# A change to a kernel

A Trainium2 kernel in Tile. Each change is traced through the code before it is run; then its result is given, and at the end why.

## The inputs

From the reference program:

~~~python
D_MODEL = 1024
BATCH = 1
SEQ = 2048
DEPTH = 1
DEC_BATCH = 1
DEC_SEQ = 32
PAST_LEN = 2048
CHUNK = 64
D_MIX = D_MODEL
N_HEADS_ATTN = 8
HEAD_DIM = 64
D_ATTN = N_HEADS_ATTN * HEAD_DIM
D_CONV = D_MIX - D_ATTN
CONV_WIDTH = 3
D_FF = 2816
FFN_CONV_WIDTH = 3
Q_BLOCK = 128
ALPHA = (2 * DEPTH) ** 0.25
BETA = (8 * DEPTH) ** -0.25
LN_EPS = 1e-5
D_IN = 3 * D_ATTN + N_HEADS_ATTN + 3 * D_CONV
SPLITS = [D_ATTN, 2 * D_ATTN, 3 * D_ATTN, 3 * D_ATTN + N_HEADS_ATTN,
          3 * D_ATTN + N_HEADS_ATTN + D_CONV, 3 * D_ATTN + N_HEADS_ATTN + 2 * D_CONV]
kernel_name = "fox_shortconv_convffn_deepnorm_stream_step"
_first_inputs = setup_inputs
_narrow_inputs = setup_inputs
~~~

The reference program's inputs, by name, type and shape:

~~~text
x_prompt: float32 [1, 2048, 1024]
x_sample: float32 [1, 32, 1024]
cache_k: float32 [1, 1, 2048, 8, 64]
cache_v: float32 [1, 1, 2048, 8, 64]
cache_logf: float32 [1, 1, 2048, 8]
state_mix_conv: float32 [1, 1, 2, 512]
state_ffn_conv: float32 [1, 1, 2, 2816]
w_in: float32 [1, 1024, 3080]
b_f: float32 [1, 8]
conv_w: float32 [1, 3, 512]
conv_b: float32 [1, 512]
w_out: float32 [1, 1024, 1024]
ln1_g: float32 [1, 1024]
ln1_b: float32 [1, 1024]
w_up: float32 [1, 1024, 5632]
ffn_conv_w: float32 [1, 3, 2816]
ffn_conv_b: float32 [1, 2816]
w_down: float32 [1, 2816, 1024]
ln2_g: float32 [1, 1024]
ln2_b: float32 [1, 1024]
~~~

## The kernel

This version passes the check below. Parts that the changes do not touch are left out, as marked.

~~~python
from contextlib import ExitStack
import concourse.bass as bass
import concourse.tile as tile
from concourse import mybir
from concourse._compat import with_exitstack
F32 = mybir.dt.float32
F32R = mybir.dt.float32r
BF16 = mybir.dt.bfloat16
AF = mybir.ActivationFunctionType
ALU = mybir.AluOpType
AX = mybir.AxisListType
PSUM = bass.MemoryType.PSUM
DRAM = bass.MemoryType.DRAM
T = 2048
TS = 32
DM = 1024
KD = 8
H = 8
NG = 4
# ... lines 20 to 25 stand in the diff
    return GT + TS if j == 0 else GT
def wide(g):
    return 528 if g == 0 else 512
class Stores:
    def __init__(self, dma):
        self.dma = dma
        self.waiting = []
    def __call__(self, out, in_):
        self.waiting.append((out, in_))
# ... lines 35 to 38 left out
    def take(self, other):
        self.waiting += other.waiting
        other.waiting = []
class Kernel:
# ... lines 43 to 48 left out
    def dma(self, out, in_, eng=None):
        plain = lambda a: a.bitcast(F32) if a.dtype == F32R else a
        (eng or self.nc.sync).dma_start(plain(out), plain(in_))
    def hi(self, out, in_, eng):
# ... lines 53 to 55 left out
        elif eng == "act":
            nc.scalar.copy(out, in_)
        else:
            nc.vector.tensor_copy(out, in_)
    def lo(self, out, in_, hi):
        self.nc.vector.tensor_tensor(out=out, in0=in_, in1=hi.bitcast(F32), op=ALU.subtract)
    def three(self, out, sh, sl, mh, ml, start, stop, **kw):
        mm = self.nc.tensor.matmul
        mm(out, sh, mh, start=start, stop=False, **kw)
        mm(out, sh, ml, start=False, stop=False, **kw)
        mm(out, sl, mh, start=False, stop=stop, **kw)
# ... lines 67 to 90 left out
    def scratch(self, dp):
        t = lambda n, s, d=F32: dp.tile(s, d, name=n)
        self.KS = [t(f"ks{c}", [H, 132, GT]) for c in range(NG)]
        self.VS = [[t(f"vs{c}_{q}", [4, 128, 4, 128]) for q in range(2)] for c in range(NG)]
        self.QH = [t(f"qh{c}", [512, width(c)]) for c in range(NG)]
        self.QL = [t(f"ql{c}", [512, width(c)]) for c in range(NG)]
        self.KSs = [t(f"kss{c}", [H, 132, GT if c < 4 else TS]) for c in range(5)]
        self.VSn = [t(f"vsn{q}", [TS, 4, 128]) for q in range(2)]
        self.MX = [t(f"mx{j}", [4, 128, KD, 128], F32) for j in range(NG)]
        self.MXs = t("mxs", [128, KD, TS], F32)
        self.AX = [t(f"ax{n}", [128, DM], F32) for n in range(16)]
# ... lines 102 to 108 stand in the diff
        for k in range(KD):
            if wide and k >= 2:
                if k % 3 == 2:
                    big = wide.tile([128, 2176], F32, tag="p", bufs=5, name="xw")
                r = big[:, n * ((k + 1) % 3):n * ((k + 1) % 3) + n]
# ... lines 114 to 119 left out
            self.lo(b, r, a)
            self.x.append((a, b))
    def pieces(self, wp):
# ... lines 123 to 125 left out
        self.order = (m(2, 0) + [v0] + m(3, 1) + [v1] + m(4, 5, 8)) * NG + m(6, 7, 9) * NG
        self.wp = wp
        for t, n, b in (("wr", 1056, 2), ("wh", 1152, 3), ("wl", 1152, 3), ("pad", 112, 1)):
            wp.tile([128, n], F32 if t in ("wr", "pad") else F32R, tag=t, bufs=b, name="at" + t)
# ... lines 130 to 132 left out
    def fetch(self, upto):
        wp = self.wp
        for s in range(len(self.halves), min(upto, 2 * len(self.order))):
            src, w = self.order[s // 2]
            cuts = [slice(0, 4)] if s else [slice(0, 1), slice(1, 2), slice(2, 4)]
            r = wp.tile([128, 4, 264], F32, tag="wr", bufs=2, name="wr")[:, :, :w]
            a, b = (wp.tile([128, 1152], F32R, tag=t, bufs=3, name=t)[:, :4 * w].rearrange("p (k c) -> p k c", k=4)
                    for t in ("wh", "wl"))
# ... lines 141 to 150 left out
    def ahead(self):
# ... lines 152 to 154 left out
    def fetch_out(self, upto, tiles=None):
# ... lines 156 to 160 left out
                a, b = (self.wp.tile([128, 1152], F32R, tag=t, bufs=3, name=t)[:, :DM] for t in ("wh", "wl"))
# ... lines 162 to 165 left out
    def product(self, j, w, half, acc):
        sl = slice(128 * half, 128 * half + 128)
        out = []
        for c0, c1 in ([(0, GT)] if j else [(0, 272), (272, 544)]):
            ps = acc()[:, :c1 - c0]
            for k in range(KD):
                (wh, wl), (xh, xl) = w[k], self.x[k]
                self.three(ps, wh[:, sl], wl[:, sl], xh[:, c0:c1], xl[:, c0:c1], k == 0, k == KD - 1)
                if k % 2 and k < KD - 1:
                    yield 1.3 * (c1 - c0) / GT
            out.append((ps, slice(c0, c1)))
        return out
    def outputs(self, banks):
        out = []
        for ps, c in banks:
# ... lines 181 to 186 left out
    def qkv(self, j, pools, acc):
# ... lines 188 to 190 left out
        st = self.stores
# ... lines 192 to 290 left out
        for s in range(6):
            w = self.weights()
            half, what = divmod(s, 3)
            if what < 2:
                for e in range(2):
                    banks = yield from self.product(j, w, e, acc)
# ... lines 297 to 310 left out
    def conv(self, j, half, pools, acc):
# ... lines 312 to 316 left out
        ys = []
        st = self.stores
        for e in range(2):
# ... lines 320 to 327 left out
            banks = yield from self.product(j, w, 0, acc)
# ... lines 329 to 332 left out
            banks = yield from self.product(j, w, 1, acc)
# ... lines 334 to 341 left out
            wd = GT if j else GT + TS + 2
# ... lines 343 to 350 left out
        for e in range(2):
            i, y = 2 * half + e, ys[e]
            st.flush()
            banks = yield from self.product(j, w, e, acc)
# ... lines 355 to 363 left out
        rows, nt = lf.shape[:2]
# ... lines 365 to 368 left out
    def sums(self, ps, s, shift):
        rows, _, nt = s.shape[:3]
        n = ps.shape[1]
        order = [(0, 0)] + [(x, t) for t in range(1, nt) for x in range(2)] + [(1, 0)]
        for m, (x, t) in enumerate(order):
            self.nc.tensor.matmul(ps[:, 128 * t:], s[:, x, t, :], self.tri[:rows, shift:shift + n - 128 * t],
                                  start=(m == 0), stop=(m == len(order) - 1))
    def rows(self, ev, st, c, dst, n):
        a = ev.tile([8, GT + TS], F32R, tag="kh", bufs=2, name="ch")[:, :n]
        b = ev.tile([8, GT + TS], F32R, tag="kl", bufs=2, name="cl")[:, :n]
        self.hi(a, c, "dve")
        self.lo(b, c, a)
        st(dst[:, 128], a)
        st(dst[:, 130], b)
# ... lines 383 to 388 left out
        st = Stores(self.dma)
# ... lines 390 to 407 left out
        st = Stores(self.dma)
# ... lines 409 to 443 left out
        nc.scalar.activation(p, p, AF.Exp, bias=neg, accum_out=tot)
        nc.vector.reciprocal(r, tot)
        nc.gpsimd.tensor_scalar(p, p, r, 1.0, op0=ALU.mult, op1=ALU.mult)
    def attend(self, j, at, mmp, ptp, op):
        nc = self.nc
        st = Stores(self.dma)
        def load(h, j=j):
            q1 = at.tile([128, GT], F32R, tag="q1", bufs=2, name="q1")
            q2 = self.q2[h % 2]
            r = slice(64 * h, 64 * h + 64)
            self.dma(q1, self.QH[j][r, :GT].unsqueeze(1).to_broadcast([64, 2, GT]))
            self.dma(q2[0:64], self.QL[j][r, :GT])
            k1, k2 = [], []
            for c in range(j + 1):
                a = at.tile([128, GT], F32R, tag="k1", bufs=5, name="k1")
                b = at.tile([66, GT], F32R, tag="k2", bufs=5, name="k2")
                self.dma(a, self.KS[c][h, 0:128])
                self.dma(b, self.KS[c][h, 0:132:2])
                k1.append(a)
                k2.append(b)
            return q1, q2, k1, k2
# ... lines 465 to 471 left out
        def scores(h, i, ins):
            q1, q2, k1, k2 = ins
            qs = slice(128 * i, 128 * i + 128)
# ... lines 475 to 478 left out
                s = mmp.tile([128, GT], F32, tag="mm", name=f"s{j}s")[:, :w]
# ... lines 480 to 485 left out
        def values(h, pair, ps, vv):
# ... lines 487 to 489 left out
            def transposed(m):
                last = m == nk // 2 - 1
# ... lines 492 to 507 left out
            for m in range(nk // 2):
                last = m == nk // 2 - 1
# ... lines 510 to 512 left out
                order = [(0, ph), (1, ph), (1, pl), (0, pl)]
                for s, (x, pp) in enumerate(order):
                    kt = 2 * m + x
                    part = last and x == 1
                    oo = o[:, 128:256] if part else o
                    cs = slice(256, 384) if part else slice(256 * x, 256 * x + 256)
# ... lines 519 to 521 left out
            t0 = at.tile([128, 256], F32, tag="ot", bufs=2, name="ot")[:64]
# ... lines 523 to 531 left out
        todo = None
        for h in range(H):
            for pair in range(2):
# ... lines 535 to 545 left out
                todo = values(h, pair, ps, vv)
        yield from todo
        self.stores.take(st)
    def attend_sample(self, qs, ev, at, mmp, ptp):
        nc = self.nc
        self.stores.flush()
        for q in qs:
# ... lines 553 to 556 left out
            for e in range(4):
                bs = slice(32 * e, 32 * e + 32)
# ... lines 559 to 566 left out
                s = mmp.tile([128, GT], F32, tag="mm", name="ss")[:, :w]
# ... lines 568 to 580 left out
            o = mmp.tile([128, 4, 128], F32, tag="mm", name="osm")
            for c in range(5):
# ... lines 583 to 592 left out
                self.lo(pl[:rows, :w], pt[:rows, :w], ph[:rows, :w])
                for b in range(nb):
                    v = ev.tile([128, 4, 128], F32R, tag="vs", bufs=2, name="vvs")[:rows]
                    if c < 4:
# ... lines 597 to 601 left out
                        self.lo(v[:, :, 64:128], f, v[:, :, 0:64])
                    else:
                        self.dma(v, self.VSn[q])
                    bs = slice(128 * b, 128 * b + 128)
                    nc.tensor.matmul(o, ph[:rows, bs], v, start=(c == 0 and b == 0), stop=False)
                    nc.tensor.matmul(o, pl[:rows, bs], v, start=False, stop=(c == 4))
                yield 4
            t0 = at.tile([128, 256], F32, tag="ot", bufs=2, name="ots")[:, :128]
            for e in range(4):
                es = slice(32 * e, 32 * e + 32)
                nc.scalar.copy(t0[es], o[es, e, :])
            t1 = at.tile([128, 256], F32, tag="os", bufs=2, name="oss")[:, :64]
            nc.vector.tensor_tensor(out=t1, in0=t0[:, 0:64], in1=t0[:, 64:128], op=ALU.add)
            pt = ptp.tile([64, 128], F32, tag="pt", name="ptx")
            nc.tensor.transpose(pt, t1, self.ident)
            t2 = at.tile([128, 256], F32, tag="ot", bufs=2, name="ox")[:64, :128]
# ... lines 618 to 632 stand in the diff
        nc.vector.tensor_scalar(v, mv[:, 1:2], EPS, None, op0=ALU.add)
        nc.scalar.sqrt(s, v)
        nc.vector.scalar_tensor_tensor(out=y, in0=y, scalar=mv[:, 0:1], in1=g[:rows], op0=ALU.subtract, op1=ALU.mult)
        nc.vector.reciprocal(r, s)
        nc.vector.tensor_scalar(e, r, r, v, op0=ALU.mult, op1=ALU.mult)
        nc.vector.tensor_scalar(e, e, -0.5, 1.5, op0=ALU.mult, op1=ALU.add)
        nc.vector.tensor_scalar(r, r, e, None, op0=ALU.mult)
        nc.vector.scalar_tensor_tensor(out=out, in0=y, scalar=r, in1=b[:rows], op0=ALU.mult, op1=ALU.add)
    def row(self, n):
        return self.rp.tile([128, 1060], F32, tag="row", bufs=6, name="row")[:, :n]
    def bank(self, pp):
        return pp.tile([128, 2, GT], F32, tag="b", bufs=4, name="b")
    def turn(self, item, ps, st):
        t, x1, rows = item
        pts = []
        for half in range(2):
            pt = ps().rearrange("p (k c) -> p k c", k=4)[:, :, :rows]
            for k in range(4):
                c = GT * half + 128 * k
                self.nc.tensor.transpose(pt[:, k, :], x1[:, c:c + 128], self.ident[:rows, :rows])
            pts.append(pt)
        xt = self.row(DM).rearrange("p (k c) -> p k c", k=KD)[:, :, :rows]
        for half, pt in enumerate(pts):
            self.nc.scalar.copy(xt[:, 4 * half:4 * half + 4], pt)
# ... lines 657 to 659 left out
        elif t < 8:
# ... lines 661 to 668 left out
    def mix(self, ra, sb, pp):
        nc = self.nc
        st = self.mst = Stores(self.dma)
        raw = lambda: ra.tile([128, DM], F32, tag="raw", bufs=3, name="m")
        def load(t, eng=None):
            rows = 128 if t < 16 else TS
            if t < 16:
                m = raw().rearrange("p (k c) -> p k c", k=KD)
                mh, ml = (ra.tile([128, KD, 128], F32R, tag=f"m{x}{t % 2}", bufs=1, name="m" + x) for x in "hl")
            else:
                m = raw().rearrange("p (k c) -> p k c", k=KD)[:, :, :rows]
                r = self.rp.tile([128, 1060], F32R, tag="row", bufs=6, name="ms")[:, :2 * KD * TS]
                r = r.rearrange("p (x k c) -> p x k c", x=2, k=KD)
                mh, ml = r[:, 0], r[:, 1]
            self.dma(m, self.MX[t // 4][t % 4] if t < 16 else self.MXs, eng)
            with self.tc.high_priority(100):
                self.hi(mh, m, "pool")
                self.lo(ml, m, mh)
            return mh, ml, pp.tile([128, DM], F32, tag="mix", bufs=3, name="mix")[:rows]
        def product(ins, half, k):
            mh, ml, ps = ins
            cs = slice(GT * half, GT * half + GT)
            self.three(ps[:, cs], mh[:, k, :], ml[:, k, :], wh[k][:, cs], wl[k][:, cs], k == 0, k == KD - 1)
        def finish(t, ps):
            rows = 128 if t < 16 else TS
            x = self.wp.tile([128, 4, 264], F32, tag="wr", bufs=2, name="x").rearrange("p a b -> p (a b)")[:rows, :DM]
            self.dma(x, self.i["xp"][128 * t:128 * t + 128] if t < 16 else self.i["xs"])
            st.flush()
            y, x1 = self.row(DM)[:rows], self.row(DM)[:rows]
            for _ in self.norm(sb, x1, y, rows, g, be, lambda cs: nc.vector.scalar_tensor_tensor(
                    out=y[:, cs], in0=x[:, cs], scalar=ALPHA, in1=ps[:, cs], op0=ALU.mult, op1=ALU.add)):
                pass
            nc.scalar.mul(y, x1, ALPHA)
            st(self.AX[t] if t < 16 else self.AXs, y)
            return t, x1, rows
        xt = lambda: pp.tile([128, GT], F32, tag="xt", bufs=2, name="pxt")
        first = {16: load(16, nc.scalar)}
        first[0] = load(0, nc.scalar)
        g = ra.tile([128, DM], F32, tag="g1", bufs=1, name="g1")
        be = ra.tile([128, DM], F32, tag="b1", bufs=1, name="b1")
        first[1] = load(1, nc.scalar)
        self.fetch_out(3)
        self.fetch_out(KD, lambda k: [ra.tile([128, DM], F32R, tag=f"wo{x}{k}", bufs=1, name="wo" + x) for x in "hl"])
        ra.tile([128, 64], F32, tag="pad", bufs=1, name="pad")
        wh, wl = zip(*self.out)
# ... lines 714 to 719 left out
        last = None
        for t in [16] + list(range(16)):
# ... lines 722 to 732 left out
            last = finish(t, ins[2])
# ... lines 734 to 737 left out
        self.fw, self.halo, self.state, self.news = t("fw", NF, 4), t("halo", NF, 2), t("state", NF, 2), t("news", NF, 2)
# ... lines 739 to 746 left out
    def split(self, w, src, hi="act"):
        self.hi(w[0], src, hi)
        self.lo(w[1], src, w[0])
    def factors(self, a, b):
        sub = lambda o, x, y: self.nc.vector.tensor_tensor(out=o, in0=x, in1=y, op=ALU.subtract)
        b11, b21, b12, b22 = a[:, 0:4], a[:, 4:8], b[:, 0:4], b[:, 4:8]
        yield "b11", b11
        yield "b21", b21
        yield "b22", b22
        sub(b11, b12, b11)
        yield "t1", b11
        sub(b12, b22, b12)
        yield "t3", b12
        sub(b22, b22, b11)
        yield "t2", b22
        sub(b21, b21, b22)
        yield "t4", b21
    LATE = ("t2", "t3", "t4")
    def pair(self, a, b, cols, st):
        for s, v in self.factors(a, b):
# ... lines 767 to 772 left out
            else:
# ... lines 774 to 776 left out
                self.lo(cols(w[:, 1]), v, cols(w[:, 0]))
    def late(self, s):
        for q in range(2):
            v = self.row(1056).rearrange("p (k c) -> p k c", k=2)
            ks = slice(2 * q, 2 * q + 2)
            self.dma(v, self.TD[s][:, ks])
# ... lines 783 to 795 stand in the diff
                if s in todo:
# ... lines 797 to 803 stand in the diff
        add = lambda o, x, y, op: nc.vector.tensor_tensor(out=o, in0=x, in1=y, op=op)
        part = lambda: self.fp.tile([128, 2, 4, 128], F32R, tag="w", bufs=self.RING, name="wp")
        raw = lambda: self.rp.tile([128, DM], F32, tag="wr", bufs=4, name="wr")
# ... lines 807 to 835 stand in the diff
            return r[:, 0:4], r[:, 4:8], a[:, 0:4], a[:, 4:8]
        def sums(g, f):
            if (g, f) not in S:
                a11, a12, a21, a22 = blocks(g, f)
                s1, s2 = (self.fp.tile([128, 4, 128], F32, tag="s", bufs=2, name="s") for _ in range(2))
                add(s1, a21, a22, ALU.add)
                add(s2, s1, a11, ALU.subtract)
                S[g, f] = s1, s2
            return S[g, f]
        def of(g, f, p):
            a11, a12, a21, a22 = blocks(g, f)
            if p == "p7":
                add(a21, a11, a21, ALU.subtract)
            if p == "p3":
                add(a12, a12, sums(g, f)[1], ALU.subtract)
            return {"p1": lambda: a11, "p2": lambda: a12, "p4": lambda: a22, "p7": lambda: a21, "p3": lambda: a12,
                    "p5": lambda: sums(g, f)[0], "p6": lambda: sums(g, f)[1]}[p]()
        def item(g, f, p):
            v = of(g, f, p)
# ... lines 855 to 862 stand in the diff
        for p, v in (("p1", a11), ("p2", a12)):
            w = as_part(self.rp.tile([128, DM], F32R, tag="wr", bufs=4, name="w" + p))
            self.split([w[:, 0], w[:, 1]], v)
            self.W[0, 0, p] = w
        yield
        w = as_part(self.rp.tile([128, 1060], F32R, tag="row", bufs=6, name="wp5"))
        low = self.row(GT).rearrange("p (a b) -> p a b", a=4)
        add(low, a21, a22, ALU.add)
        self.split([w[:, 0], w[:, 1]], low)
        self.W[0, 0, "p5"] = w
        self.held = 3
        yield
        for g in range(2):
            for f in range(NF + 1):
                todo = ["p1", "p6", "p5", "p2", "p7"] if f else ["p1", "p2", "p5", "p6", "p7"]
                if g == 0 and f == 0:
                    todo = todo[3:]
                elif f < NF:
                    while ("u", g, f) not in R:
                        yield
                    yield 1
                    item(g, f, todo.pop(0))
                if f:
# ... lines 886 to 919 stand in the diff
        while self.cost and most and self.held + self.cost <= self.RING:
            self.held += self.cost
            self.cost = next(self.made, 0)
            most -= 1
    def up(self, g, eb, pp, starts=()):
        nc = self.nc
        n = wide(g)
        cuts = [(0, 264), (264, 528)] if g == 0 else [(0, 512)]
        add = lambda o, x, y, op=ALU.add: nc.vector.tensor_tensor(out=o, in0=x, in1=y, op=op)
        starts = list(starts)
        def bank():
            ps = self.bank(pp)
            return ps[:, :, :264] if g == 0 else ps[:, 0]
        def product(ps, f, p, s, start):
            w, x = self.W.pop((g, f, p)), self.X[s][g]
            for b, (c0, c1) in enumerate(cuts):
                out = ps[:, b] if g == 0 else ps
                for k in range(4):
                    self.three(out, w[:, 0, k], w[:, 1, k], x[:, 0, k, c0:c1], x[:, 1, k, c0:c1],
                               start and k == 0, k == 3, skip_group_check=not start)
            self.held -= 1
        def parts(ps, to, h, off, samples):
            prompt = to[:, off:off + 2 * GT]
            if g:
                return [(ps.rearrange("p (q c) -> p q c", q=4),
                         prompt.rearrange("p (q h c) -> p q h c", q=4, h=2)[:, :, h])]
            return [(ps[:, :, 0:256].rearrange("p b (q c) -> p b q c", q=2),
                     prompt.rearrange("p (b q h c) -> p b q h c", b=2, q=2, h=2)[:, :, :, h]),
                    (ps[:, :, 256:264], to[:, samples + 16 * h:samples + 16 * h + 16].rearrange("p (b c) -> p b c", b=2))]
        w = 2 * GT + (TS + 2 if g == 0 else 0)
        live = {}
        def p1(f):
# ... lines 952 to 960 stand in the diff
        def p2(f):
            e = bank()
            product(e, f, "p2", "b21", True)
            with self.tc.high_priority(60):
                for s, o in parts(e, live[f][1], 0, 2, 2 * GT + 4):
                    add(o, s, o)
        def p6(f):
            a, gt = live[f][:2]
            product(a, f, "p6", "t2", False)
            with self.tc.high_priority(60):
                for s, o in parts(a, gt, 1, 2, 2 * GT + 4):
                    nc.scalar.copy(o, s)
        def p5(f):
            live[f][3] = c = bank()
            product(c, f, "p5", "t1", True)
        def p7(f):
            a, gt, val, c = live[f]
            product(a, f, "p7", "t3", False)
            with self.tc.high_priority(60):
                for s, o in parts(a, val, 1, 0, 2 * GT):
                    nc.scalar.copy(o, s)
            with self.tc.high_priority(60):
                for s, o in parts(c, val, 1, 0, 2 * GT):
                    add(o, s, o)
        def p4(f):
            a, gt, val, c = live[f]
            product(a, f, "p4", "t4", False)
            with self.tc.high_priority(60):
                for s, o in parts(a, val, 0, 0, 2 * GT):
                    nc.scalar.copy(o, s)
        def p3(f):
            a, gt, val, c = live[f]
            product(c, f, "p3", "b22", False)
# ... lines 994 to 1009 stand in the diff
            nc.scalar.activation(z, z, AF.Silu)
        def close(f):
            a, gt, val, z = live.pop(f)
# ... lines 1013 to 1019 stand in the diff
                steps.append(lambda: p1(f))
            if f:
                steps += [lambda: p4(f - 1), lambda: p3(f - 1)]
            late = f == 0
            if f < NF:
                steps += [lambda: p2(f)] if late else [lambda: p6(f)]
            if f:
                steps.append(lambda: taps(f - 1))
            if f < NF:
                steps.append(lambda: p5(f))
            if f:
                steps.append(lambda: gate(f - 1))
            if f < NF:
                steps += [lambda: p6(f)] if late else [lambda: p2(f)]
            if f:
                steps.append(lambda: close(f - 1))
            if f < NF:
                steps.append(lambda: p7(f))
            for s in steps:
# ... lines 1039 to 1045 stand in the diff
            self.dma(self.o["ffns"], self.news)
# ... lines 1047 to 1119 stand in the diff
        tc, nc = self.tc, self.nc
        with ExitStack() as top:
            cp = top.enter_context(tc.tile_pool(name="const", bufs=1))
            self.constants(cp)
            self.scratch(top.enter_context(tc.tile_pool(name="scratch", bufs=1, space=DRAM)))
            wst = ExitStack()
            wpool = lambda nm, **kw: wst.enter_context(tc.tile_pool(name=nm, **kw))
            with ExitStack() as st:
# ... lines 1128 to 1132 left out
                acon.tile([128, 48], F32, tag="pad", bufs=1, name="pad")
                ev.tile([128, 16], F32, tag="pad", bufs=1, name="pad")
# ... lines 1135 to 1143 left out
                mmp = pool("mm", 4, space=PSUM)
                ptp = pool("pt", 3, space=PSUM)
                op = pool("op", 1, space=PSUM)
                acc = lambda: mmp.tile([128, GT], F32, tag="mm", name=f"pm")
                qkv = lambda j: self.qkv(j, pools, acc)
                conv = lambda j, half: self.conv(j, half, pools, acc)
                sample = lambda q: self.attend_sample([q], ev, at, mmp, ptp)
# ... lines 1151 to 1154 left out
                merge([(114, [attend(2)]), (150, [qkv(3), together([(44, [sample(0)]), (48, [conv(3, 0)])])])])
                merge([(165, [attend(3)]), (178, [conv(0, 1), together([(44, [sample(1)]), (60, [conv(1, 1), conv(2, 1)])]), conv(3, 1)])])
# ... lines 1157 to 1165 left out
            self.W, self.made, self.held, self.cost = {}, self.left(), 0, None
            right = lambda st: lambda nm, **kw: opened(st)(nm, side="right", **kw)
            with ExitStack() as st:
                pool = right(st)
                last = self.mix(pool("mix"), pool("norm1"), opened(st)("mixp", space=PSUM))
# ... lines 1171 to 1182 stand in the diff
                self.mst.flush()
            def norms():
                self.dma(self.g2, self.i["ln2_g"].to_broadcast([128, DM]))
                self.dma(self.b2, self.i["ln2_b"].to_broadcast([128, DM]))
            lates = [lambda s=s: self.late(s) for s in self.LATE]
            self.up(0, fp, pp, lates[:1] + [self.more] + lates[1:] + [turn, norms])
            self.down(0, fp, pp)
            self.up(1, fp, pp)
            self.down(1, fp, pp)
def together(streams):
    state = [[0.0, total, iter(gens), None] for total, gens in streams]
    while state:
        s = min(state, key=lambda s: s[0] / max(s[1], 1))
        try:
            if s[3] is None:
                s[3] = next(s[2])
            cost = next(s[3])
            s[0] += cost
            yield cost
        except StopIteration:
            try:
                s[3] = next(s[2])
            except StopIteration:
                state.remove(s)
def merge(streams):
    for _ in together(streams):
        pass
def layout(a):
# ... lines 1211 to 1215 left out
    tiles = lambda m: m.reshape(KD, 128, -1).transpose(1, 0, 2)
# ... lines 1217 to 1220 left out
    mm = [two(q, 0), two(q, 1), two(k, 0), two(k, 1)]
# ... lines 1222 to 1225 left out
    state = lambda s, n: s.reshape(2, n, 128).transpose(2, 1, 0)
# ... lines 1227 to 1266 left out
def kernel(**inputs):
# ... lines 1268 to 1272 left out
    ins = {n: nc.dram_tensor(f"in_{n}", x.shape, mybir.dt.from_np(x.dtype), kind="ExternalInput").ap()
# ... lines 1274 to 1280 left out
    state = lambda m: m.reshape(1, 1, 2, -1)
# ... lines 1282 to 1295 left out
~~~

## The check

Each version is built for the chip and then run in the instruction-level simulator with its race detector on. The run must end, and the outputs must be finite and agree with the reference within bounds. A version can fail by a data race, a semaphore race, a deadlock, NaN or inf, wrong values, a read of memory that it has not written, or a refusal by the build. The simulator fills memory that was never written with NaN and refuses most reads of bytes that still belong to an earlier tile. Tile gives a tile its slot at its first write; tiles of one tag take their slots in the order in which the code first writes them, while other ready work may be reordered; a deadlock over slots is found when the kernel is built.

## Change 1, to the kernel above

~~~diff
--- before.py
+++ after.py
@@ -20,6 +20,8 @@
 GT = 512
 FF = 2816
 NF = 22
+NK = 11
+PAIRED = [f // 2 + NK * (f % 2) for f in range(NF)]
 ALPHA = 2.0 ** 0.25
 EPS = 1e-5
 def width(j):
@@ -102,7 +104,10 @@
         self.AXs = t("axs", [TS, DM], F32)
         self.XT = t("xt", [KD, 128, 2, GT], F32)
         self.TD = {n: t("td" + n, [128, 4, wide(0)], F32) for n in self.LATE}
-        self.ACT = [[t(f"act{g}_{f}", [128, 2 * wide(g)], F32) for f in range(NF)] for g in range(2)]
+        self.V = [[[t(f"v{n}{g}_{k}", [128, c], F32) for n, c in (("a", 1024), ("b", 1024), ("s", 1024), ("d", 512))]
+                   for k in range(NK)] for g in range(2)]
+        self.VM = t("vm", [128, NF, TS], F32)
+        self.TW = [t(f"tw{k}", [128, 4, GT], F32) for k in range(NK)]
     def load_x(self, j, xp, wide=None):
         n = width(j)
         self.x = []
@@ -618,15 +623,16 @@
             nc.vector.tensor_copy(t2, pt)
             for e in range(4):
                 self.dma(self.MXs[64 * (e % 2):64 * (e % 2) + 64, 2 * q + e // 2, :], t2[:, 32 * e:32 * e + 32])
-    def norm(self, sp, out, y, rows, g, b, parts):
-        nc = self.nc
-        st = sp.tile([128, 2, 6], F32, tag="st", bufs=2, name="st")[:rows]
+    def norm(self, sp, out, y, rows, g, b, parts, order=(0, 1), deep=2):
+        nc = self.nc
+        st = sp.tile([128, 2, 6], F32, tag="st", bufs=deep, name="st")[:rows]
+        for c in order:
+            cs = slice(GT * c, GT * c + GT)
+            if parts:
+                parts(cs)
+            nc.vector.bn_stats(st[:, c, :], y[:, cs])
+            yield
         mv = sp.tile([128, 2], F32, tag="mv", bufs=2, name="mv")[:rows]
-        for c in range(2):
-            cs = slice(GT * c, GT * c + GT)
-            parts(cs)
-            nc.vector.bn_stats(st[:, c, :], y[:, cs])
-        yield
         nc.vector.bn_aggr(mv, st.rearrange("p a b -> p (a b)"))
         w = sp.tile([128, 4], F32, tag="sw", bufs=2, name="sw")[:rows]
         v, s, r, e = (w[:, c:c + 1] for c in range(4))
@@ -783,13 +789,15 @@
             self.split([self.X[s][0][:, x, ks] for x in range(2)], v)
     def build(self):
         for k in range(4):
-            r = self.row(1024).rearrange("p (r c) -> p r c", r=2)
-            q = self.row(1024).rearrange("p (r c) -> p r c", r=2)
+            r = self.fp.tile([128, 1060], F32, tag="z", bufs=1, name="r")[:, :2 * GT].rearrange("p (r c) -> p r c", r=2)
+            q = [self.fp.tile([128, 4, 128], F32, tag="s", bufs=2, name="q").rearrange("p a b -> p (a b)")
+                 for _ in range(2)]
             self.dma(r, self.XT[k])
-            self.dma(q, self.XT[k + 4])
+            for x in range(2):
+                self.dma(q[x], self.XT[k + 4][:, x])
             yield
             sub = lambda o, x, y: self.nc.vector.tensor_tensor(out=o, in0=x, in1=y, op=ALU.subtract)
-            b11, b12, b21, b22 = r[:, 0], r[:, 1], q[:, 0], q[:, 1]
+            b11, b12, b21, b22 = r[:, 0], r[:, 1], q[0], q[1]
             src = {"b11": b11, "b21": b21, "b22": b22, "t1": b11, "t3": b12, "t2": b22, "t4": b21}
             todo = {"t1": (b12, b11), "t3": (b22, b12), "t2": (b22, b11), "t4": (b21, b22)}
             for s in self.SETS:
@@ -797,7 +805,26 @@
                     sub(src[s], *todo[s])
                 self.split([self.X[s][1][:, x, k] for x in range(2)], src[s])
                 yield
-    DOWN = [[[0, 1, 2], [3, 4, 5], [6, 7, 16]], [[8, 9, 10, 11], [12, 13, 14, 15]]]
+    DOWN = ("p2", "p1", "p5", "p6", "p3", "p7", "p4")
+    def steps(self, g):
+        out = []
+        sample = iter(range(NF if g == 0 else 0))
+        for p in self.DOWN:
+            for k in range(NK):
+                out.append(("d", g, p, k))
+                for f in [f for f, _ in zip(sample, range((0, 3, 3, 3, 3, 2)[min(k, 5)]))]:
+                    out.append(("s", f))
+        return out
+    def sources(self, g, p, k):
+        wd = lambda r, c: self.i["w_down"][128 * (k + NK * r):128 * (k + NK * r) + 128, GT * c:GT * c + GT]
+        a, b, s, d = self.V[g][k]
+        tw = self.TW[k]
+        half = lambda v, h: v.rearrange("p (q h c) -> p q h c", q=4, h=2)[:, :, h]
+        return {"p1": (half(a, 0), wd(0, 0)), "p7": (half(a, 1), tw[:, 1]),
+                "p2": (half(b, 0), wd(1, 0)), "p4": (half(b, 1), tw[:, 2]),
+                "p5": (s[:, 0:GT].rearrange("p (q c) -> p q c", q=4), tw[:, 0]),
+                "p6": (s[:, GT:].rearrange("p (q c) -> p q c", q=4), tw[:, 3]),
+                "p3": (d.rearrange("p (q c) -> p q c", q=4), wd(1, 1))}[p]
     RING = 9
     def left(self):
         nc = self.nc
@@ -807,29 +834,34 @@
         loads = []
         for g in range(2):
             loads += [("u", g, f) for f in range(NF)]
-            loads += [("d", g, gi, f) for gi in range(len(self.DOWN[g])) for f in range(NF)]
+            loads += self.steps(g)
         R = {}
         def load(key):
-            r, a = raw(), raw()
+            r = raw()
             if key[0] == "u":
-                f = key[2]
+                a = raw()
+                f = PAIRED[key[2]]
                 self.dma(r, self.i["w_g"][f].rearrange("p a b -> p (a b)"))
                 self.dma(a, self.i["w_val"][f].rearrange("p a b -> p (a b)"))
+                R[key] = r, a
+            elif key[0] == "s":
+                f = key[1]
+                self.dma(r, self.i["w_down"][128 * f:128 * f + 128])
+                R[key] = r
             else:
-                _, g, gi, f = key
-                tiles = self.DOWN[g][gi]
-                n = 128 * len([t for t in tiles if t < 16])
-                t0 = 128 * (tiles[0] - 8 * g)
-                self.dma(r, self.i["w_down"][128 * f:128 * f + 128])
-                self.dma(a[:, :n], self.ACT[g][f][:, t0:t0 + n])
-                if 16 in tiles:
-                    self.dma(a[:, n:n + TS], self.ACT[g][f][:, 2 * GT:])
-            R[key] = r, a
+                x, w = self.sources(*key[1:])
+                self.dma(r[:, :GT].rearrange("p (q c) -> p q c", q=4), x)
+                self.dma(r[:, GT:], w)
+                R[key] = r
         queue = iter(loads)
-        def more():
-            k = next(queue, None)
-            if k:
-                load(k)
+        ahead = [next(queue)]
+        free = [4]
+        def more(n=0):
+            free[0] += n
+            while ahead[0] and free[0] >= (2 if ahead[0][0] == "u" else 1):
+                free[0] -= 2 if ahead[0][0] == "u" else 1
+                load(ahead[0])
+                ahead[0] = next(queue, None)
         S = {}
         def blocks(g, f):
             r, a = (x.rearrange("p (a b) -> p a b", a=8) for x in R["u", g, f])
@@ -855,8 +887,9 @@
             w = part()
             self.split([w[:, 0], w[:, 1]], v)
             self.W[g, f, p] = w
-        self.more = more
+        self.more = lambda: more(2)
         as_part = lambda w: w[:, :DM].rearrange("p (x a b) -> p x a b", x=2, a=4)
+        free[0] -= 2
         more()
         yield
         a11, a12, a21, a22 = blocks(0, 0)
@@ -886,34 +919,35 @@
                     for p in ("p4", "p3"):
                         yield 1
                         item(g, f - 1, p)
-                    more()
                     R.pop(("u", g, f - 1))
                     S.pop((g, f - 1))
+                    more(2)
                 if f < NF:
                     for p in todo:
                         yield 1
                         item(g, f, p)
-            for gi, tiles in enumerate(self.DOWN[g]):
-                n = 128 * len([t for t in tiles if t < 16])
-                for f in range(NF):
-                    yield 3
-                    if (gi, f) != (0, 0):
-                        more()
-                    r, a = R.pop(("d", g, gi, f))
+            if g == 0:
+                sm, self.gated = [], False
+            for key in self.steps(g):
+                if key[0] == "s" and not len(sm):
+                    while not self.gated:
+                        yield
+                    m = raw()[:, :NF * TS].rearrange("p (f c) -> p f c", f=NF)
+                    self.dma(m, self.VM)
+                    for q in range(2):
+                        v = self.fp.tile([128, DM], F32R, tag="yx", bufs=2, name="sm")[:, :NK * 2 * TS]
+                        v = v.rearrange("p (f x c) -> p f x c", f=NK, x=2)
+                        self.split([v[:, :, 0], v[:, :, 1]], m[:, NK * q:NK * q + NK])
+                        sm += [v[:, f] for f in range(NK)]
+                yield 2
+                r = R.pop(key)
+                parts = []
+                for h in range(2):
                     v = part().rearrange("p x a b -> p x (a b)")
-                    if 16 in tiles:
-                        self.split([v[:, 0, :n], v[:, 1, :n]], a[:, :n])
-                        self.split([v[:, 0, n:n + TS], v[:, 0, n + TS:n + 2 * TS]], a[:, n:n + TS])
-                    else:
-                        self.split([v[:, 0, :n], v[:, 1, :n]], a[:, :n])
-                    ws = []
-                    for h in range(2):
-                        w = part().rearrange("p x a b -> p x (a b)")
-                        self.split([w[:, 0], w[:, 1]], r[:, GT * h:GT * h + GT])
-                        ws.append(w)
-                    self.W["d", g, gi, f] = v, ws
-            if g == 0:
-                more()
+                    self.split([v[:, 0], v[:, 1]], r[:, GT * h:GT * h + GT])
+                    parts.append(v)
+                self.W[key] = (sm[key[1]], parts) if key[0] == "s" else parts
+                more(1)
     def refill(self, most=100):
         if self.cost is None:
             self.cost = next(self.made)
@@ -952,9 +986,9 @@
             a, gt, val = bank(), self.row(1060), self.row(2 * n)
             live[f] = [a, gt, val, None]
             product(a, f, "p1", "b11", True)
-            nc.vector.tensor_copy(gt[:, 0:2], self.halo[:, f])
+            nc.vector.tensor_copy(gt[:, 0:2], self.halo[:, PAIRED[f]])
             if g == 0:
-                nc.vector.tensor_copy(gt[:, 2 * GT + 2:2 * GT + 4], self.state[:, f])
+                nc.vector.tensor_copy(gt[:, 2 * GT + 2:2 * GT + 4], self.state[:, PAIRED[f]])
             with self.tc.high_priority(60):
                 for s, o in parts(a, gt, 0, 2, 2 * GT + 4):
                     nc.scalar.copy(o, s)
@@ -994,16 +1028,16 @@
             with self.tc.high_priority(60):
                 for s, o in parts(c, gt, 1, 2, 2 * GT + 4):
                     add(o, s, o)
-            nc.vector.tensor_copy(self.halo[:, f], gt[:, 2 * GT:2 * GT + 2])
+            nc.vector.tensor_copy(self.halo[:, PAIRED[f]], gt[:, 2 * GT:2 * GT + 2])
             if g == 0:
-                nc.vector.tensor_copy(self.news[:, f], gt[:, 2 * GT + TS + 2:2 * GT + TS + 4])
+                nc.vector.tensor_copy(self.news[:, PAIRED[f]], gt[:, 2 * GT + TS + 2:2 * GT + TS + 4])
             z = eb.tile([128, 1060], F32, tag="z", bufs=1, name="z")[:, :w]
             live[f][3] = z
-            nc.scalar.activation(z, gt[:, 0:w], AF.Identity, bias=self.fw[:, f, 3:4], scale=self.fw[:, f, 0:1])
+            nc.scalar.activation(z, gt[:, 0:w], AF.Identity, bias=self.fw[:, PAIRED[f], 3:4], scale=self.fw[:, PAIRED[f], 0:1])
         def taps(f):
             a, gt, val, z = live[f]
             for tap in (1, 2):
-                nc.vector.scalar_tensor_tensor(out=z, in0=gt[:, tap:tap + w], scalar=self.fw[:, f, tap:tap + 1],
+                nc.vector.scalar_tensor_tensor(out=z, in0=gt[:, tap:tap + w], scalar=self.fw[:, PAIRED[f], tap:tap + 1],
                                                in1=z, op0=ALU.mult, op1=ALU.add)
         def gate(f):
             z = live[f][3]
@@ -1013,7 +1047,42 @@
             add(val[:, :2 * GT], val[:, :2 * GT], z[:, :2 * GT], ALU.mult)
             if g == 0:
                 add(val[:, 2 * GT:], val[:, 2 * GT:], z[:, 2 * GT + 2:], ALU.mult)
-            self.dma(self.ACT[g][f], val)
+                self.dma(self.VM[:, PAIRED[f]], val[:, 2 * GT:])
+            if f % 2:
+                sums(f // 2, self.even_val, val)
+            else:
+                self.even_val = val
+        pool = lambda o, x, y, op: nc.gpsimd.tensor_tensor(out=o, in0=x, in1=y, op=op)
+        extra = lambda: eb.tile([128, DM], F32, tag="yx", bufs=2, name="yx")
+        later = []
+        def after(n, fn):
+            later.append([n, fn])
+        def sums(k, va, vb):
+            half = lambda v, h: v[:, :2 * GT].rearrange("p (q h c) -> p q h c", q=4, h=2)[:, :, h]
+            a, b, c, d = self.V[g][k]
+            a11, a21, a12, a22 = half(va, 0), half(va, 1), half(vb, 0), half(vb, 1)
+            self.dma(b, vb[:, :2 * GT])
+            ss = extra()
+            s1, s2 = (ss[:, GT * x:GT * x + GT].rearrange("p (q c) -> p q c", q=4) for x in range(2))
+            pool(s1, a21, a22, ALU.add)
+            pool(a21, a11, a21, ALU.subtract)
+            pool(s2, s1, a11, ALU.subtract)
+            pool(a12, a12, s2, ALU.subtract)
+            after(3, lambda: self.dma(a, va[:, :2 * GT]))
+            after(3, lambda: self.dma(c, ss))
+            after(5, lambda: self.dma(d.rearrange("p (q c) -> p q c", q=4), a12))
+        def weight_sums(x):
+            k, cs = x // 2, slice(256 * (x % 2), 256 * (x % 2) + 256)
+            t = extra().rearrange("p (b c) -> p b c", b=4)
+            for r in range(2):
+                rows = 128 * (k + NK * r)
+                self.dma(t[:, 2 * r:2 * r + 2],
+                         self.i["w_down"][rows:rows + 128].rearrange("p (h c) -> p h c", h=2)[:, :, cs])
+            pool(t[:, 0], t[:, 1], t[:, 0], ALU.subtract)
+            pool(t[:, 1], t[:, 3], t[:, 1], ALU.subtract)
+            pool(t[:, 3], t[:, 3], t[:, 0], ALU.subtract)
+            pool(t[:, 2], t[:, 2], t[:, 3], ALU.subtract)
+            after(4, lambda: self.dma(self.TW[k][:, :, cs], t))
         for f in range(NF + 1):
             steps = []
             if f < NF:
@@ -1039,7 +1108,17 @@
                 s()
                 if starts:
                     starts.pop(0)()
+                for x in later:
+                    x[0] -= 1
+                for x in [x for x in later if not x[0]]:
+                    later.remove(x)
+                    x[1]()
                 self.refill()
+            if g == 0 and 0 < f:
+                weight_sums(f - 1)
+        for x in later:
+            x[1]()
+        self.gated = True
         if g:
             self.dma(self.o["ffnp"], self.halo)
         else:
@@ -1047,73 +1126,119 @@
     def down(self, g, sb, pp):
         nc = self.nc
         build = self.build() if g == 0 else iter(())
-        for gi, tiles in enumerate(self.DOWN[g]):
-            rows = lambda t: 128 if t < 16 else TS
-            n = 128 * len([t for t in tiles if t < 16])
-            banks = {}
-            last = g == 1 and gi == 1
-            head = 2 if gi == 0 else 0
-            tail = 3 if last else 2
-            def add(t, f):
-                v, ws = self.W["d", g, gi, f]
-                if t not in banks:
-                    banks[t] = self.bank(pp)
-                ah, al = v[:, 0], v[:, 1]
-                start, stop = f == 0, f == NF - 1
-                for h in range(2):
-                    wh, wl = ws[h][:, 0], ws[h][:, 1]
-                    ps = banks[t][:, h]
-                    if t < 16:
-                        ts = slice(128 * tiles.index(t), 128 * tiles.index(t) + 128)
-                        self.three(ps, ah[:, ts], al[:, ts], wh, wl, start, stop)
-                    else:
-                        steps = [(2 * TS, wh), (TS, wl)]
-                        for rr, ww in (reversed(steps) if stop else steps):
-                            nc.tensor.matmul(ps[:rr], ah[:, n:n + rr], ww,
-                                             start=start and rr > TS, stop=stop and rr > TS)
-            def free(f):
-                self.W.pop(("d", g, gi, f))
-                self.held -= 3
+        spare = lambda: sb.tile([128, DM], F32, tag="yx", bufs=2, name="y")
+        self.K = {}
+        y = {}
+        todo = []
+        def residual(t, tile):
+            y[t] = tile[:128 if t < 16 else TS]
+            self.dma(y[t], self.AX[t] if t < 16 else self.AXs)
+        def finish(t, order):
+            rows = 128 if t < 16 else TS
+            norm = self.norm(sb, y[t], y[t], rows, self.g2, self.b2, None, order, 6)
+            yield from norm
+            self.dma(self.o["y"][128 * t:128 * t + 128] if t < 16 else self.o["ys"], y[t])
+            y.pop(t)
+        def work():
+            while todo:
+                try:
+                    next(todo[0])
+                    return
+                except StopIteration:
+                    todo.pop(0)
+        def take(s, h, c):
+            def of(q):
+                o = y[8 * g + 2 * q + h][:, GT * c:GT * c + GT]
+                with self.tc.high_priority(60):
+                    nc.vector.tensor_tensor(out=o, in0=self.K[s][q], in1=o, op=ALU.add)
+            return of
+        def banks():
+            b = [self.bank(pp) for _ in range(2)]
+            return [b[q // 2][:, q % 2] for q in range(4)]
+        def sample(f):
+            m, ws = self.W.pop(("s", f))
+            start, stop = f == 0, f == NF - 1
+            both = m.rearrange("p x c -> p (x c)")
+            for h in range(2):
+                steps = [(2 * TS, both, 0), (TS, m[:, 0], 1)]
+                for rr, mm, x in (reversed(steps) if stop else steps):
+                    nc.tensor.matmul(small[:rr, h], mm, ws[h][:, x], start=start and x == 0, stop=stop and x == 0)
+            self.held -= 2
+            self.refill()
+        def product(p, s, start, each, head=0, tail=0):
+            if start:
+                self.K[s] = banks()
+            def add(q, k):
+                v, w = self.W["d", g, p, k]
+                qs = slice(128 * q, 128 * q + 128)
+                self.three(self.K[s][q], v[:, 0, qs], v[:, 1, qs], w[:, 0], w[:, 1],
+                           start and k == 0, k == NK - 1, skip_group_check=not start)
+            def free(k):
+                self.W.pop(("d", g, p, k))
+                self.held -= 2
                 self.refill()
-            for t in tiles:
-                for f in range(head):
-                    add(t, f)
-            for f in range(head):
-                free(f)
-            for f in range(head, NF - tail):
-                for t in tiles:
-                    add(t, f)
-                free(f)
-                if gi:
+                work()
+                if p != "p2":
                     next(build, None)
-            todo = iter(())
-            for t in tiles:
-                for f in range(NF - tail, NF):
-                    add(t, f)
-                if t == tiles[-1]:
-                    for f in range(NF - tail, NF):
-                        free(f)
-                m = rows(t)
-                y = self.row(DM)[:m]
-                self.dma(y, self.AX[t] if t < 16 else self.AXs)
-                ps = banks[t].rearrange("p a b -> p (a b)")
-                def total(cs, t=t, m=m, y=y, ps=ps):
-                    if t == 16:
-                        lo = self.row(GT)[:TS]
-                        nc.scalar.copy(lo, ps[TS:2 * TS, cs])
-                        nc.vector.tensor_tensor(out=y[:, cs], in0=lo, in1=y[:, cs], op=ALU.add)
-                    nc.vector.tensor_tensor(out=y[:, cs], in0=ps[:m, cs], in1=y[:, cs], op=ALU.add)
-                def close(t=t, m=m, y=y, total=total):
-                    norm = self.norm(sb, y, y, m, self.g2, self.b2, total)
-                    next(norm)
-                    yield
-                    next(norm, None)
-                    self.dma(self.o["y"][128 * t:128 * t + 128] if t < 16 else self.o["ys"], y)
-                c = close()
-                next(c)
-                next(todo, None)
-                todo = c
-            next(todo, None)
+            for q in range(4):
+                for k in range(head):
+                    add(q, k)
+            for k in range(NK - tail):
+                if k >= head:
+                    for q in range(4):
+                        add(q, k)
+                if k >= head - 1:
+                    for x in range(head if k == head - 1 else 1):
+                        free(k - (head - 1 - x) if k == head - 1 else k)
+                        if p == "p2" and g == 0:
+                            while [w for w in self.W if w[0] == "s"]:
+                                sample(min(w[1] for w in self.W if w[0] == "s"))
+            for q in range(4):
+                for k in range(NK - tail, NK):
+                    add(q, k)
+                if q == 3:
+                    for k in range(NK - tail, NK):
+                        free(k)
+                each(q)
+        if g == 0:
+            small = self.bank(pp)
+        for q in range(4):
+            residual(8 * g + 2 * q, self.row(DM))
+        product("p2", "b", True, take("b", 0, 0), head=2)
+        if g == 0:
+            residual(16, self.row(DM))
+            low = self.row(DM)[:TS]
+            for h in range(2):
+                cs = slice(GT * h, GT * h + GT)
+                nc.scalar.copy(low[:, cs], small[TS:2 * TS, h])
+                nc.vector.tensor_tensor(out=y[16][:, cs], in0=small[:TS, h], in1=y[16][:, cs], op=ALU.add)
+            nc.vector.tensor_tensor(out=y[16], in0=low, in1=y[16], op=ALU.add)
+            todo.append(finish(16, (0, 1)))
+        product("p1", "a", True, take("a", 0, 0), head=2 if g == 0 else 0)
+        for q in range(4):
+            residual(8 * g + 2 * q + 1, self.row(DM) if q < 2 else spare())
+        product("p5", "b", True, take("b", 1, 1))
+        product("p6", "a", False, take("a", 0, 1))
+        product("p3", "b", False, take("b", 0, 1))
+        todo += [finish(8 * g + 2 * q, (0, 1)) for q in range(4)]
+        product("p7", "a", False, take("a", 1, 1), tail=2)
+        ends = [finish(8 * g + 2 * q + 1, (1, 0)) for q in range(4)]
+        firsts = iter(ends)
+        def first():
+            for e in firsts:
+                next(e)
+                yield
+        todo.append(first())
+        last = take("a", 1, 0)
+        def end(q):
+            last(q)
+            next(ends[q])
+            if q:
+                for _ in ends[q - 1]:
+                    pass
+        product("p4", "a", False, end, head=2, tail=4)
+        for _ in ends[3]:
+            pass
         for _ in build:
             pass
     def run(self):
@@ -1171,12 +1296,13 @@
             wst.close()
             self.fp = fp = right(top)("feed")
             pp = opened(top)("feedp", space=PSUM)
+            fp.tile([128, DM], F32, tag="yx", bufs=2, name="yx")
             fp.tile([128, 1060], F32, tag="z", bufs=1, name="z")
             fp.tile([128, 4, 128], F32, tag="s", bufs=2, name="s")
             self.refill()
             self.open_sets(fp, self.LATE)
             self.g2, self.b2 = (fp.tile([128, DM], F32, name=nm) for nm in ("g2", "b2"))
-            fp.tile([128, 176], F32, tag="pad", bufs=1, name="pad")
+            fp.tile([128, 112], F32, tag="pad", bufs=1, name="pad")
             def turn():
                 ps = self.bank(pp)
                 self.turn(last, lambda it=iter(range(2)): ps[:, next(it)], self.mst)
~~~

### Trace

1. The diff, hunk by hunk.
- `NK`, `PAIRED`: the order of the 22 feed-forward tiles.
- `scratch`: `ACT` goes. DRAM tiles `V`, `VM`, `TW` come.
- `norm`: new `order` and `deep`; `parts` may be None; one yield per half.
- `build`: uses tags `z` and `s` instead of two `row` tiles.
- `DOWN`, `steps`, `sources`: seven block products plus sample items.
- `left`: load accounting over four `wr` slots, one or two per item; `sm` tiles in tag `yx`.
- `up`: `PAIRED` indices, `sums`, `weight_sums`, and delayed DMAs through `later`.
- `down`: rewritten around banks `K["a"]`, `K["b"]` and `small`.
- `run`: tag `yx` with two buffers, and a smaller pad.

2. `PAIRED`. f=0 gives 0, f=1 gives 11, f=2 gives 1, f=21 gives 21. So `va` is tile k and `vb` is tile k+11, matching `rows = 128 * (k + NK * r)`. Loads, halo, state, news and fw all use `PAIRED`. This closes.

3. Does the algebra hold? `weight_sums` starts with t0..t3 = B11, B12, B21, B22. It leaves t0=B12-B11, t1=B22-B12, t3=B22-t0, t2=B21-t3. `sums` gives s1=A21+A22, a21=A11-A21, s2=s1-A11, a12=A12-s2. `sources` pairs p5 with tw0, p7 with tw1, p4 with tw2 and p6 with tw3. Bank a collects p1, then p6, p7, p4. Bank b collects p2, and a restarted b collects p5, then p3.
- C11 = p2 + p1, by `take("b", 0, 0)` and `take("a", 0, 0)`.
- C22 = p5 + (p1+p6+p7).
- C12 = (p5+p3) + (p1+p6).
- C21 = p1+p6+p7+p4, where p4 carries B21-T2, so the sign is plus.
All four are right.

4. Delayed DMAs and `row`, six buffers. `close(f-1)` with f-1 odd queues counts 3 and 5. The same trip decrements them to 2 and 4, `p7` to 1 and 3, and `p1(f+1)` to 0 and 2. When `p1(f+1)` takes its tiles, va, vb, gt(f), val(f), gt(f+1) and val(f+1) are live: six of six. The count-5 DMA fires after `p3(f)`. At `p1(f+2)` five are live. At f=22 `for x in later: x[1]()` flushes the rest. The raw `b` DMA is issued before the Pool subtraction that alters a12, and Tile orders that overwrite.

5. `yx`, two buffers. `ss` and one weight tile `t` overlap. `ss` is stored after the next `p1`, and `t` after four more steps. The next `extra()` comes later. The Pool operands are all SBUF. `sm` is built only after `self.gated`. Does `self.gated = False` land after the True? The `next()` that makes p3 of f=21 runs on through that assignment before `up` consumes the item. No.

6. `wr`, four buffers. At the first sample item four loads are outstanding and `m = raw()` is a fifth. Does it deadlock? m's DMA waits for the oldest load, whose release needs only its split into `part()` tiles. That split does not depend on m, so it is ready work and may go first. No cycle shows.

7. `down` rows. Four residuals, y[16] and `low` make six; `low` and y[16] finish before the later odd residuals need their slots. Banks: `small` takes one and b two. `a` takes two more, and `small` is read out before that in the code.

8. The sample items. `sample = iter(range(NF if g == 0 else 0))` is consumed by `zip(sample, range((0, 3, 3, 3, 3, 2)[min(k, 5)]))`. Which iterator does zip advance first? The left one, `sample`. When the range is exhausted, a value has already been taken from `sample` and is dropped. By hand, for p2:
- k=0: range(0). 0 is taken and dropped; nothing is emitted.
- k=1: emits 1, 2, 3; drops 4.
- k=2: emits 5, 6, 7; drops 8.
- k=3: emits 9, 10, 11; drops 12.
- k=4: emits 13, 14, 15; drops 16.
- k=5: emits 17, 18; drops 19.
- k=6: emits 20, 21, then `sample` is empty.
Items 0, 4, 8, 12, 16 and 19 never exist. `loads` and the generator both call `steps`, so they agree, and no KeyError exposes the loss.

9. Does `down` cope? `while [w for w in self.W if w[0] == "s"]` runs whatever is present, so the first call is `sample(1)`. There `start, stop = f == 0, f == NF - 1` gives start False. Every matmul into `small[:rr, h]` therefore has start False, because f=0 never comes. The call passes no `skip_group_check`, although `product` passes it for each product that resumes a bank.

10. What does `small` hold then? It is a fresh `self.bank(pp)` tile with no memset. Its slot is one of the four `b` slots rotated throughout `up(0)`, whose matmuls wrote columns 0..263 of each bank on all partitions. The Trainium skill's PSUM page states that a matmul without `first_mm` adds where the written bit is set and overwrites where it is clear. It also states that only TensorE changes the bits. On those columns the bits are set by the earlier tile's matmuls, so `sample(1)` adds onto the earlier tile's sums. That reads bytes the new tile never wrote. Columns 264..511 do not depend on what the bank held before: each start in `up(0)` clears the bits of the whole bank, so there `sample(1)` overwrites. This happens on every schedule, whichever slot is given.

11. If that accumulation were let through, `y[16]` would still take `small`, which lacks six of 22 tiles and carries stale sums. The `ys` output would then be wrong. The values are certainly bad; only the manner of failure is open.

12. `first()` and `end(q)`. `next(ends[q])` needs the first half already taken. p7 and p4 give 11 + 7 `work()` calls before p4's tail, against roughly 12 needed. This closes.

13. Weighing. The algebra, slot counts and delayed stores close. The dropped zip items do not. Their first effect is an accumulation without a start into a bank holding an earlier tile's results, met in `down(0)` during p2. The missing terms surface only at `ys`, later. Whether the check names the fault as a stale read, as a group-check refusal, or only as wrong values is not settled by printed lines. The stale accumulation is met first, so a read of another tile's PSUM bytes is the forecast.

Verdict before the run: it reads memory that it has not written, or goes out of bounds (chance of passing: 4 in 100).

### Result

The version read memory that it had not written, or went out of bounds.

~~~text
RuntimeError: Attempt to read data for psum tensor b_20316 (id: 959) accessed memory that's potentially conflicting with
  - b_20008 (line 650, 
~~~

## Trying a fix

Steps 8 to 10 found this. b_20316 is likely the `small` bank and b_20008 an earlier `b` tile in its slot; the cut message's line 650 goes with b_20008. `steps` must emit all 22 sample items, 0 first, so that `sample(0)` starts the bank.

~~~diff
--- before.py
+++ after.py
@@ -813,5 +813,5 @@
             for k in range(NK):
                 out.append(("d", g, p, k))
-                for f in [f for f, _ in zip(sample, range((0, 3, 3, 3, 3, 2)[min(k, 5)]))]:
+                for f in [f for _, f in zip(range((0, 3, 3, 3, 3, 2)[min(k, 5)]), sample)]:
                     out.append(("s", f))
         return out
~~~

With the range first, zip stops before it takes a value. The k=1 to 4 slots emit 0 to 11 and k=5 to 9 emit 12 to 21, so `sample(0)` starts both halves of `small` and `sample(21)` stops them. Loads and generator share `steps`. Four two-part items fit `RING`, and `down` drains samples before it needs the next k. Six more items slightly raise the slot risk at `m = raw()`; a hidden later fault remains possible. Chance of passing: 85 in 100.

The patched version passed the check.

The run confirms that reordering the `zip` arguments lets the build and all checked outputs pass; the patched version was not run on a chip. It cures the fault: `sample(0)` opens both halves of `small`, and all 22 items contribute. Nothing of the change is given up: the sample items stay interleaved with p2. An explicit list of items per k in `steps` would serve as well.

## Why change 1 failed

The rule that decides the case is on the Trainium skill's PSUM page: a matmul without a start adds where the written bit is set and overwrites where it is clear. Refusing the stale bytes is the checker's own rule.

Before the change, `down` walked f from 0 to `NF - 1` for tile 16 with plain ranges. The item on which `start = f == 0` rests was therefore always there.

A chip would be harmed (not run): `y[16]` would lack six weight tiles and take in old sums wherever bits were set, with no error raised.

The trace in hindsight. The forecast was right. Step 8 decided it by asking which iterator `zip` advances first; its list of six dropped items recounts correctly. Steps 9 and 10 carried this to a group without a start in a reused bank. The result settles the doubt left open in step 13: the checker names a conflicting read, neither a group-check refusal nor wrong values. Step 6 closed on "No cycle shows", resting on reordering of ready work; the patched version keeps `m = raw()` and builds and runs.

To carry over. When a change shares one iterator between several `zip` calls, write out the first trips and see which argument is advanced first. If an accumulation's start depends on a particular item, such as `f == 0`, confirm that this item is really emitted.
